# A change to a kernel

A Trainium2 kernel in raw Bass. Each change is traced through the code before it is run; then its result is given, and at the end why.

## The inputs

From the reference program:

~~~python
D_MODEL = 1024
BATCH = 1
SEQ = 256
DEPTH = 2
DN_HEADS = 8
DN_DK = 128
DN_DV = 128
DN_CONV = 4
DN_CHUNK = 64
SB_HEADS = 8
SB_DH = 64
SB_BLOCK = 128
D_FF = 3584
N_EXPERTS = 8
TOP_K = 2
MOE_BLOCK = 128
EPS = 1e-6
N_DENSE = (DEPTH + 1) // 2
N_MOE = DEPTH // 2
N_BRANCH = 2
DN_QK = DN_HEADS * DN_DK
DN_V = DN_HEADS * DN_DV
SB_W = SB_HEADS * SB_DH
_WIDTHS = (2 * DN_QK + DN_V, DN_V, DN_HEADS, DN_HEADS, SB_W, SB_W, SB_W, N_BRANCH * D_MODEL)
IN_COLS = sum(_WIDTHS)
SPLIT_AT = tuple(int(s) for s in np.cumsum(_WIDTHS)[:-1])
N_A_LAYERS = DEPTH // 2
N_B_LAYERS = DEPTH - N_A_LAYERS
D_FF_2 = 2816
RMS_EPS = 1e-6
S5_GROUP_CH = 16
S5_GROUPS = D_MODEL // S5_GROUP_CH
S5_STATE = 64
DT_MIN = 0.001
DT_MAX = 0.1
N_HEADS = 16
HEAD_DIM = D_MODEL // N_HEADS
N_KV_HEADS = 4
Q_PER_KV = N_HEADS // N_KV_HEADS
CMP_LEN = 32
CMP_STRIDE = 16
CMP_HIDDEN = 2 * HEAD_DIM
SEL_LEN = 64
SEL_TOPN = 8
WIN = 512
WIN_QB = 128
SEL_QB = 64
N_BRANCH_2 = 3
ATTN_SCALE = HEAD_DIM ** -0.5
def setup_inputs(seed=0):
    out = dict(first_inputs(seed))
    for name, value in second_inputs(seed + 1).items():
        if name != "x":
            out[name + "_2"] = value
    return out
def setup_inputs(seed=0):
    import zlib
    import numpy as np
    out = dict(_drawn_inputs(seed))
    spreads = {}
    factors = {'dn_out_norm': 4.417,
     'router_b': 4.964,
     'ffn1_norm_2': 4.886,
     'mix_norm_2': 6.028,
     'ffn2_norm_2': 5.365,
     's5_a_re_2': 64.0,
     's5_a_im_2': 2.705,
     's5_log_dt_2': 2.775,
     's5_b_re_2': 3.764,
     's5_b_im_2': 3.806,
     's5_c_re_2': 3.769,
     's5_c_im_2': 3.762,
     'kv_norm_2': 8.0,
     'k_norm_cmp_2': 36.566,
     'k_norm_slc_2': 8.0,
     'k_norm_win_2': 8.0,
     'cmp_pos_k_2': 8.0,
     'q_norm_2': 8.0,
     'cmp_pos_v_2': 8.0}
    for name, (base, spread) in spreads.items():
        noise = np.random.default_rng([zlib.crc32(name.encode()), seed]).standard_normal(out[name].shape)
        drawn = base * np.exp(spread * noise) if base else spread * noise
        out[name] = __import__('jax').numpy.asarray(drawn.astype(out[name].dtype))
    for name, factor in factors.items():
        out[name] = (out[name] * factor).astype(out[name].dtype)
    return out
~~~

## The kernel

This version passes the check below. Parts that the changes do not touch are left out, as marked.

~~~python
from contextlib import ExitStack
import concourse.bass as bass
from concourse import mybir
import numpy as np
F32 = mybir.dt.float32
U32 = mybir.dt.uint32
F32R = mybir.dt.float32r
ALU = mybir.AluOpType
ACT = mybir.ActivationFunctionType
AX = mybir.AxisListType.X
P = 128
TOK = 256
NT = TOK // P
D = 1024
KT = D // P
# ... lines 16 to 19 left out
EXPERTS = 8
BLK1 = FF1 // 256
# ... lines 22 to 24 left out
QH = 16
# ... lines 26 to 28 left out
RING = 6
UNIT = 2048
TWO_PI = 2 * np.pi
def columns(spec):
    at, out = 0, {}
    for name, width in spec:
        out[name] = at
        at += width
    out["width"] = at
    return out
CC = columns([("ident", 128), ("ones", 128), ("half_ones", 128), ("upper", 128), ("lower_strict", 128),
              ("key_after", 128), ("level0_lower", 128), ("level", 7 * 128), ("stick_mask", 384), ("iota", 8),
              ("cmp_add", NT * NCMP), ("cmp_mul", NT * NCMP), ("onehot", 511)])
PC = columns([("c", 8), ("ada_b", 96), ("norm_mix", 16), ("norm_ffn", 16), ("conv_w", 192), ("dn_out_norm", 2),
              ("dt_bias", 32), ("a_log", 32), ("final_norm", 8), ("router_b", 16), ("ffn1_norm", 16),
              ("mix_norm", 16), ("ffn2_norm", 16), ("s5_d", 8), ("kv_norm", 8), ("k_norm_cmp", 1),
# ... lines 45 to 55 stand in the diff
FINAL_NORM = 4
def program(nc, A):
    ctx = ExitStack()
    with ctx:
        def sb(name, cols, dt=F32):
            return ctx.enter_context(nc.sbuf_tensor(name, [P, cols], dt))
        sems = {}
        def sem(name):
            if name not in sems:
                sems[name] = ctx.enter_context(nc.semaphore(name))
            return sems[name]
        ATTENTION = dict(attn_vector=("kv_sq", "cmp_src", "kv_ms", "k_normed", "bias_tab", "kc_sq", "kc_ms", "q_sq", "q_ms", "cmp_arg", "cmp_p"),
                         attn_tensor=("kv_sum", "kv_vt", "bias_ps", "hid_ps", "cmp_ps", "kc_sum", "gate_logits", "q_sum", "cmp_logits", "cmp_pt"),
                         attn_scalar=("kv_rs", "hid", "kc_rs", "gate_exp", "q_rs", "cmp_exp"))
        def event(name):
            for group, names in ATTENTION.items():
                if name in names:
                    return sem(group), names.index(name) + 1
        def at(name, count, stage=0, total=None):
            return sem(name), stage * (TOTAL[name] if total is None else total) + count
        with ExitStack() as plain:
            ring = [plain.enter_context(nc.sbuf_tensor(f"ring{r}", [P, UNIT], F32)) for r in range(RING)]
        ring_low = [sb(f"ring_low{r}", UNIT, F32R) for r in range(RING)]
        X = sb("x", KT * TOK)
        CON = sb("constants", CC["width"])
        PAR = sb("parameters", PC["width"])
        WORK = 28160
        HB, FSB, FGB = WORK, WORK + 2048, WORK + 3072
        with nc.sbuf_tensor("before_gathered", [P, 8192], F32), nc.sbuf_tensor("gathered", [P, 8192], F32) as GATHERED:
            pass
        with nc.sbuf_tensor("big", [P, WORK], F32) as BIG, nc.sbuf_tensor("tail", [P, 4096], F32) as TAIL:
            pass
        PARTS = sb("parts", WORK, F32R)
        TAIL_PARTS = sb("tail_parts", 4096, F32R)
        H = TAIL[:, 0:KT * TOK]
        FS = TAIL[:, 2048:3072]
        FG = TAIL[:, 3072:4096]
        RS = sb("inverse_rms", TOK)
# ... lines 94 to 99 stand in the diff
        PS = ctx.enter_context(nc.psum_tensor("banks", [P, 8 * 512], F32))
        bank = [PS[:, b * 512:(b + 1) * 512] for b in range(8)]
        def view(t, off, dims, p0=0, pn=P):
            if t is BIG and off >= WORK:
                t, off = TAIL, off - WORK
            a = t if isinstance(t, bass.AP) else t[:, :]
            row = a.ap[0][0]
            return bass.AP(tensor=a.tensor, offset=a.offset + p0 * row + off, ap=[[row, pn]] + dims)
        def con(name, width=128, extra=0, p0=0, pn=P):
            return CON[p0:p0 + pn, CC[name] + extra:CC[name] + extra + width]
        def par(name, width, extra=0, p0=0, pn=P):
            return PAR[p0:p0 + pn, PC[name] + extra:PC[name] + extra + width]
        ident = con("ident")
        ones = con("ones")
        half_ones = con("half_ones")
        upper = con("upper")
        PROJ, CONV, SC = 0, 15360, 21504
        Z_, SBQ, SBK, SBV, GATES = 24 * TOK, 32 * TOK, 36 * TOK, 40 * TOK, 44 * TOK
        SLOT = dict(A=0, B=2048, C=4096, D=SC, E=SC + 2048, F=SC + 4096)
# ... lines 119 to 126 left out
        ACC = 0
# ... lines 128 to 136 left out
        def big(off, width, p0=0, pn=P):
            if off >= WORK:
                return TAIL[p0:p0 + pn, off - WORK:off - WORK + width]
            return BIG[p0:p0 + pn, off:off + width]
# ... lines 141 to 148 left out
        ROOM = ROOM_MIX = (SLOT["E"], SLOT["D"], SLOT["F"])
# ... lines 150 to 155 left out
        SPLITS, SPLIT_BLOCKS = {}, {}
        splits = blocks_before = 0
        for name, count in (("w_in0", 0), ("ffn", BLK1), ("w_in1", 0), ("ffn1_0", BLK2), ("ffn2_0", BLK2), ("ffn1_1", BLK2),
                            ("ffn2_1", BLK2)):
            SPLITS[name], SPLIT_BLOCKS[name] = splits, blocks_before
            splits += 3 * count if count else PROJECTIONS
            blocks_before += count
        INPUTS = {name: i for i, name in enumerate(SPLITS)}
# ... lines 164 to 167 left out
        MOE = UN["moe"]
        XHL = ((22528, 23552), (26624, WORK))
        XSLOT = (XW, XW + UNIT, XW + 2 * UNIT, SEL)
        def w1_at(b):
            return 3 * b - 1 if b else 0
        def w2_at(b):
            return 3 * b + 4 if b + 1 < BLK1 else 3 * BLK1 - 1
        def slot_at(q):
            return XSLOT[q % 4]
        def loop_rounds(blocks):
# ... lines 178 to 183 stand in the diff
            ins.then_inc(sem(name), 1)
            eng.wait_ge(sem(name), steps[name])
        stage_no = {}
# ... lines 187 to 192 left out
        def _(sp):
            sp.dma_start(PAR[:, :], A["par"]).then_inc(sem("inputs"), 16)
            sp.dma_start(CON[:, :], A["con"]).then_inc(sem("inputs"), 16)
# ... lines 196 to 214 stand in the diff
                    q = 2 + 3 * (BLK1 * e + b)
                    here = MOE + 3 * BLK1 * e
                    if e + 1 < EXPERTS or b + 1 < BLK1:
                        nxt = here + w1_at(b + 1) if b + 1 < BLK1 else here + 3 * BLK1
                        pair_half(q, i, nxt, 0)
                        pair_half(q + 1, i, nxt, 1)
                    else:
# ... lines 222 to 228 stand in the diff
                expert_units(i, 0)
                expert_units(i, 1)
            expert_units(0, EXPERTS - 2)
            expert_units(0, EXPERTS - 1)
            rest = MOE + 3 * BLK1 * EXPERTS
# ... lines 234 to 248 stand in the diff
            sp.wait_ge(sem("stored"), 64)
        @stage.tensor
        def _(pe):
            def arrived(n, more=0):
                pe.wait_ge(sem(f"loaded{n % RING}"), more * 16 + 16 * (n // RING + 1))
            def tile(n, k):
                return ring[n % RING][:, k * P:(k + 1) * P]
            def cols_unit(n, dst, kt=KT, tiles=2, src=H, rounds=0, width=TOK, src_off=0, normed=None):
                arrived(n, rounds)
                for t in range(tiles):
                    for k in range(kt):
                        if normed is not None and t == 0:
                            pe.wait_ge(*at("normed", k + 1, normed))
                        mm = pe.matmul(dst(t), tile(n, k * tiles + t),
                                       src[:, src_off + k * width:src_off + (k + 1) * width],
                                       start=(k == 0), stop=(k == kt - 1))
                mm.then_inc(sem("unit_done"), 1)
            def half(b, t):
                return bank[b][:, t * TOK:(t + 1) * TOK]
            def norm(i, b):
                for t in range(KT):
                    if t % 2 == 0:
# ... lines 271 to 287 stand in the diff
                return pe.matmul(o, low, in_high, start=False, stop=stop, **kw)
            def cols_split(n, dst, room, first=None):
                for t in range(2):
                    for k in range(KT):
                        if first is not None and t == 0 and k % 2 == 0:
                            pe.wait_ge(*at("h_low", k // 2 + 1, INPUTS[first]))
                        c = (k * 2 + t) * P
                        mm = product(dst(t), parts(w_high(room, n) + c, P), ring_low[n % RING][:, c:c + P],
                                     parts(h_high(room) + k * TOK, TOK), parts(HB + k * TOK, TOK), k == 0, k == KT - 1)
                mm.then_inc(sem("unit_done"), 1)
            def project(l):
                for k in range(KT):
                    pe.wait_ge(*at("normed", k + 1, 2 * l))
                    for n in range(NT):
                        mm = pe.matmul(bank[6][:, n * 16:n * 16 + 16], H[:, k * TOK + n * P:k * TOK + (n + 1) * P],
                                       par("w_ba", 16, l * 128 + k * 16), start=(k == 0 and n == 0), stop=(k == KT - 1),
# ... lines 304 to 306 left out
                with pe.Fori(0, PROJECTIONS // RING) as i:
                    for u in range(RING):
                        pe.wait_ge(sem("evac"), l * 30 + i * RING + u + 1)
                        pe.wait_ge(sem("w_low"), i * RING + (SPLITS[f"w_in{l}"] + u + 1))
# ... lines 311 to 313 left out
            def delta(l):
# ... lines 315 to 325 left out
                pe.matmul(bank[4][:, 16:32], ones, SM[:, 64:80], start=True, stop=True).then_inc(sem("cum"), 1)
# ... lines 327 to 443 left out
            def down(n, par2, first=False, rounds=0):
# ... lines 445 to 450 left out
                mm.then_inc(sem("unit_done"), 1)
            def slots_up(i, q, k_half, block, xh, xl):
# ... lines 453 to 460 left out
                mm.then_inc(sem("unit_done"), 1)
            def slots_down(i, q, block, b, acc):
# ... lines 463 to 472 left out
                mm.then_inc(sem("unit_done"), 1)
# ... lines 474 to 504 left out
            def dense_up(i, q, block):
# ... lines 506 to 513 left out
                mm.then_inc(sem("unit_done"), 2)
# ... lines 515 to 533 left out
            def ffn_split(name, blocks, base, room):
                n, sp0, b0 = UN[name], SPLITS[name], SPLIT_BLOCKS[name]
                def step(p, i=0):
                    which, b = unit_role(p)
                    if p == 3 * blocks - 1:
                        which, b = 2, blocks - 1
                    elif which == 2 and p > 4:
                        b = b - 1
                    r = (n + p) % RING
                    pe.wait_ge(sem("w_low"), i * RING + (sp0 + p + 1))
                    if which < 2:
                        if b > 1:
                            pe.wait_ge(sem("gated"), i * 2 + (base + b - 1))
                        cols_split(n + p, lambda t: half(2 * (b % 2) + which, t), room, name if p == 0 else None)
                    else:
                        pe.wait_ge(sem("g_low"), i * 2 + (b0 + b + 1))
                        def out(o, f):
                            c = (f * KT + o) * P
                            g = (b % 2) * 512 + f * TOK
                            return product(half(4 + o // 2, o % 2), parts(w_high(room, n + p) + c, P),
# ... lines 554 to 559 stand in the diff
                                if o % 2 and o < KT - 1:
                                    mm.then_inc(sem("bank_out"), 1)
                        else:
                            for f in range(2):
                                for o in range(KT):
                                    mm = out(o, f)
                        mm.then_inc(sem("unit_done"), 1)
                for p in range(5):
                    step(p)
                with pe.Fori(0, loop_rounds(blocks)) as i:
                    for p in range(5, 11):
                        step(p, i)
# ... lines 572 to 582 stand in the diff
                combine(l)
                norm(2 * l + 1, 7)
                if l == 0:
                    ffn_split("ffn", BLK1, 0, ROOM)
# ... lines 587 to 593 left out
                for n in range(NT):
                    for k in range(KT):
                        mm = pe.matmul(bank[0][:, n * 8:n * 8 + 8], H[:, k * TOK + n * P:k * TOK + (n + 1) * P],
                                       par("router_w", 8, k * 8), start=(k == 0), stop=(k == KT - 1))
# ... lines 598 to 605 left out
                pe.matmul(bank[5][:, 128:256], ones, upper, start=True, stop=True).then_inc(sem("places"), 1)
# ... lines 607 to 793 left out
        def _(ve):
            def lk(ins):
                link(ve, "vector_step", ins)
            def tt(out, a, b, op):
                return ve.tensor_tensor(out, a, b, op)
            def norm_v(i, scale_off, shift, dst=None, split=None, room=ROOM):
                dst = H if dst is None else dst
                def h_low(c):
# ... lines 802 to 804 left out
                    tt(parts(HB + c * 512, 512), H[:, c * 512:(c + 1) * 512], parts(h_high(room) + c * 512, 512).bitcast(F32),
                       ALU.subtract).then_inc(sem("h_low"), 1)
                if split is not None:
                    w_low(UN[split], SPLITS[split] + 1, room)
                if i in SUMMED:
                    ve.wait_ge(*at("norm_rs", 1, SUMMED.index(i)))
                for t in range(KT):
                    w = NSC[:, t:t + 1] if scale_off is None else par(scale_off[0], 1, scale_off[1] + t)
                    ve.scalar_tensor_tensor(dst[:, t * TOK:(t + 1) * TOK], X[:, t * TOK:(t + 1) * TOK], w, RS[:, :],
# ... lines 814 to 816 left out
                if split is not None:
                    h_low(3)
                    w_low(UN[split] + 1, SPLITS[split] + 2, room)
            def w_low(n, count, room, i=0):
                ve.wait_ge(sem("w_high"), i * RING + count)
# ... lines 822 to 828 stand in the diff
                    g = (b % 2) * 512
                    if which == 1:
                        ve.wait_ge(sem("silu"), i * 2 + (base + b + 1))
                        ve.wait_ge(sem("unit_done"), i * RING + (n + p + 1))
                        tt(FG[:, g:g + 512], FS[:, g:g + 512], bank[2 * (b % 2) + 1][:, :], ALU.mult)\
                            .then_inc(sem("gated"), 1)
                    if p + 2 < 3 * blocks:
                        w_low(n + p + 2, sp0 + p + 3, room, i)
                    if which == 1:
# ... lines 838 to 843 stand in the diff
                    for p in range(5, 11):
                        step(p, i)
                for p in range(5 + 6 * loop_rounds(blocks), 3 * blocks - 1):
                    step(p)
            def slots_low(i, q):
                ve.wait_ge(sem("x_high"), i * 84 + (q + 1))
                r = (MOE + q) % RING
                tt(ring_low[r][:, :], ring[r][:, :], parts(slot_at(q), UNIT).bitcast(F32), ALU.subtract).then_inc(sem("x_low"), 1)
            def slots_in_low(i, e):
                ve.wait_ge(sem("xh_high"), i * 2 + (e + 1))
                xh, xl = XHL[e % 2]
                tt(parts(xl, 1024), GATHERED[:, bass.ds(i * 2048 + e * 1024, 1024)], parts(xh, 1024).bitcast(F32), ALU.subtract)\
                    .then_inc(sem("xh_low"), 1)
            def slots_gate(i, q, block):
                g = block % 2 * 512
                ve.wait_ge(sem("silu"), i * 28 + (BLK1 + block + 1))
                ve.wait_ge(sem("unit_done"), i * 84 + (MOE + q + 1))
                tt(FG[:, g:g + TOK], FS[:, g:g + TOK], bank[block % 2][:, TOK:2 * TOK], ALU.mult).then_inc(sem("gated"), 1)
            def slots_expert_v(i, e):
# ... lines 863 to 881 left out
                ve.wait_ge(sem("unit_done"), i * 84 + (MOE + last + 1))
# ... lines 883 to 896 left out
            def dense_gate(i, q, block):
                g = block % 2 * 512
                ve.wait_ge(sem("silu"), i * 28 + (BLK1 + block + 1))
                ve.wait_ge(sem("unit_done"), i * 84 + (MOE + q + 1))
                tt(FG[:, g:g + 512], FS[:, g:g + 512], bank[2 * (block % 2) + 1][:, :], ALU.mult).then_inc(sem("gated"), 1)
            def dense_expert_v(i, e):
# ... lines 903 to 907 left out
                ve.wait_ge(sem("unit_done"), i * 84 + (MOE + last + 1))
# ... lines 909 to 916 left out
            def experts_dense_v():
                ve.memset(GATHERED[:, :], 0.0)
                dense_gate(0, 1, 0)
                with ve.Fori(0, EXPERTS // 2 - 1) as i:
# ... lines 921 to 925 left out
            ve.wait_ge(sem("c_act"), 1)
            def weigh(u, done, rounds):
                ve.wait_ge(sem(f"loaded{u}"), rounds * 16 + 16 * (done // RING + 1))
                if not (isinstance(rounds, int) and done < 2):
                    ve.wait_ge(sem("unit_done"), rounds * RING + (done - 1))
                for k in range(KT):
# ... lines 932 to 948 stand in the diff
                    ve.wait_ge(*at("bank_out", b + 1, stage))
                else:
                    ve.wait_ge(sem("unit_done"), UN[name] + 3 * blocks)
            def mod(l, part, t=0, w=8):
                return MOD[:, l * 48 + part * 8 + t:l * 48 + part * 8 + t + w]
            for l in range(LAYERS):
                lk(ve.scalar_tensor_tensor(NSC[:, :], mod(l, 1), 1.0, par("norm_mix", 8, l * 8), ALU.add, ALU.mult))
                name = f"w_in{l}"
                norm_v(norms, None, True, split=name, room=ROOM_MIX)
# ... lines 958 to 963 stand in the diff
                    else:
                        ve.wait_ge(sem("conv_tap"), i * 4 + (l * 12 + j))
                    for t in range(KT):
                        x0 = i * 2048 + (PROJ + t * TOK)
                        y0 = i * 2048 + (CONV + t * TOK)
                        wj = PAR[:, bass.ds(i * 32 + (PC["conv_w"] + l * 96 + t * 4 + 3 - j), 1)]
                        if j == 0:
                            ins = ve.tensor_scalar(BIG[:, bass.ds(y0, TOK)], BIG[:, bass.ds(x0, TOK)], wj, None, ALU.mult)
                        else:
# ... lines 973 to 986 stand in the diff
                lk(ve.reciprocal(SM[:, 0:16], SM[:, 0:16]))
                lk(tt(view(SM, 16, [[8, 2], [1, 8]]), view(bank[6], 8, [[16, 2], [1, 8]]),
                      view(PAR, PC["dt_bias"] + l * 16, [[8, 2], [1, 8]]), ALU.add))
# ... lines 990 to 993 left out
                tt(view(BIG, SLOT["A"], [[P, 16], [1, P]]), view(CON, CC["upper"], [[0, 16], [1, P]]),
# ... lines 995 to 1051 left out
                lk(ve.tensor_copy(big(SLOT["A"], 512), bank[0][:, :]))
                lk(ve.tensor_copy(big(SLOT["A"] + 512, 512), bank[1][:, :]))
# ... lines 1054 to 1059 left out
                lk(ve.tensor_copy(big(SLOT["A"] + 1024, 512), bank[6][:, :]))
                lk(ve.tensor_copy(big(SLOT["A"] + 1536, 512), bank[7][:, :]))
# ... lines 1062 to 1089 left out
                n = UN[f"up{l}"]
                for b in range(4):
                    ve.wait_ge(sem("unit_done"), n + b + 1)
                    tt(big(SLOT["D"] + b * 512, 512), bank[b][:, :], big(GATES + b * 512, 512), ALU.mult)
                ve.wait_ge(sem("unit_done"), n + 6)
# ... lines 1095 to 1098 left out
                n = UN[f"w_out{l}"]
                for t in range(KT):
                    ve.wait_ge(sem("unit_done"), n + t // 2 + 1)
                    ins = ve.scalar_tensor_tensor(X[:, t * TOK:(t + 1) * TOK], bank[t // 2][:, (t % 2) * TOK:(t % 2 + 1) * TOK],
                                                  mod(l, 2, t, 1), X[:, t * TOK:(t + 1) * TOK], ALU.mult, ALU.add)
                    if t % 2:
                        ins.then_inc(sem("x_new"), 1)
                lk(ve.scalar_tensor_tensor(NSC[:, :], mod(l, 4), 1.0, par("norm_ffn", 8, l * 8), ALU.add, ALU.mult))
# ... lines 1107 to 1113 stand in the diff
                                                      mod(l, 5, t, 1), X[:, t * TOK:(t + 1) * TOK], ALU.mult, ALU.add)
                        if t % 2:
                            ins.then_inc(sem("x_new"), 1)
                    continue
                ve.wait_ge(sem("logits"), 1)
                lk(tt(SM[:, 0:16], bank[0][:, 0:16], par("router_b", 16), ALU.add))
# ... lines 1120 to 1179 left out
                for b in range(4):
# ... lines 1181 to 1185 left out
                    ins.then_inc(sem("x_new"), 1)
# ... lines 1187 to 1189 left out
            def ffn2(name, l, last=False):
                nonlocal norms, done_blocks
                which = name[:4] + "_norm"
                room = ROOM2.get(name, ROOM)
# ... lines 1194 to 1197 left out
                for b in range(4):
                    x_ready(b, name, BLK2, 1 + ("ffn1_0", "ffn2_0", "ffn1_1", "ffn2_1").index(name))
                    ve.scalar_tensor_tensor(X[:, b * 512:(b + 1) * 512], bank[4 + b][:, :], 0.5, X[:, b * 512:(b + 1) * 512],
                                            ALU.mult, ALU.add).then_inc(sem("result" if last else "x_new"), 1)
# ... lines 1202 to 1307 left out
            for b in range(4):
                ve.wait_ge(sem("glu_sig"), b + 1)
                lk(tt(big(SLOT["D"] + b * 512, 512), big(SLOT["D"] + b * 512, 512), big(YB + b * 512, 512), ALU.mult))
                tt(X[:, b * 512:(b + 1) * 512], X[:, b * 512:(b + 1) * 512], big(SLOT["D"] + b * 512, 512), ALU.add)\
                    .then_inc(sem("x_new"), 1)
# ... lines 1313 to 1315 left out
            for u in range(6):
                ve.wait_ge(sem("unit_done"), UN["kv"] + u + 1)
# ... lines 1318 to 1373 left out
            for u in range(4):
                ve.wait_ge(sem("unit_done"), UN["q"] + u + 1)
# ... lines 1376 to 1449 left out
            for b in range(4):
                ve.wait_ge(sem("unit_done"), UN["w_o"] + b + 1)
                tt(X[:, b * 512:(b + 1) * 512], X[:, b * 512:(b + 1) * 512], bank[b][:, :], ALU.add).then_inc(sem("x_new"), 1)
            ffn2("ffn2_1", 1, last=True)
        @stage.scalar
        def _(se):
            act = se.activation
            def lk(ins):
                link(se, "scalar_step", ins)
            def w_hi(n, room, i=0):
                se.wait_ge(sem(f"loaded{n % RING}"), i * 16 + 16 * (n // RING + 1))
                se.wait_ge(sem("unit_done"), i * RING + (n - 1))
                act(parts(w_high(room, n), UNIT), ring[n % RING][:, :], ACT.Copy).then_inc(sem("w_high"), 1)
            def ffn_split_s(name, blocks, base, room):
                n, b0 = UN[name], SPLIT_BLOCKS[name]
                def step(p, i=0):
                    which, b = unit_role(p)
                    g = (b % 2) * 512
                    if p + 2 < 3 * blocks:
                        w_hi(n + p + 2, room, i)
                    if which == 0:
                        se.wait_ge(sem("unit_done"), i * RING + (n + p + 1))
                        if b > 1:
                            se.wait_ge(sem("g_low"), i * 2 + (b0 + b - 1))
                        act(FS[:, g:g + 512], bank[2 * (b % 2)][:, :], ACT.Silu).then_inc(sem("silu"), 1)
                    if which == 1:
                        se.wait_ge(sem("gated"), i * 2 + (base + b + 1))
                        act(parts(FSB + g, 512), FG[:, g:g + 512], ACT.Copy).then_inc(sem("g_high"), 1)
# ... lines 1478 to 1484 left out
            def norm_s(i, shift=None, split=None, room=ROOM):
# ... lines 1486 to 1489 left out
                if i in SUMMED:
                    se.preload_act_table_set("natural_log_exp_and_others")
                    for c in range(4):
                        if i in UPDATED:
                            se.wait_ge(*at("x_new", c + 1, UPDATED.index(i)))
# ... lines 1495 to 1499 left out
                if i in SUMMED:
                    se.wait_ge(*at("norm_sum", 1, SUMMED.index(i)))
                    lk(act(LNB[:, :], bank[NORM_BANK[i]][:, 0:TOK], ACT.Ln, bias=EPSB[:, 0:1], scale=1 / D))
                    act(RS[:, :], LNB[:, :], ACT.Exp, scale=-0.5).then_inc(sem("norm_rs"), 1)
                for t in range(KT):
                    if shift is not None:
                        l, part = shift
                        se.wait_ge(sem("norm_scaled"), counts["scaled"] + t + 1)
                        act(H[:, t * TOK:(t + 1) * TOK], H[:, t * TOK:(t + 1) * TOK], ACT.Identity,
                            bias=MOD[:, l * 48 + part * 8 + t:l * 48 + part * 8 + t + 1]).then_inc(sem("normed"), 1)
                    if split is not None and t % 2:
                        c = t // 2
                        se.wait_ge(*at("normed", t + 1, i))
                        act(parts(h_high(room) + c * 512, 512), H[:, c * 512:(c + 1) * 512], ACT.Copy).then_inc(sem("h_high"), 1)
# ... lines 1514 to 1516 left out
            def slots_high(i, q):
                r = (MOE + q) % RING
                se.wait_ge(sem(f"loaded{r}"), i * (14 * 16) + 16 * ((MOE + q) // RING + 1))
                if q >= 4:
                    se.wait_ge(sem("unit_done"), i * 84 + (MOE + q - 3))
                act(parts(slot_at(q), UNIT), ring[r][:, :], ACT.Copy).then_inc(sem("x_high"), 1)
# ... lines 1523 to 1525 left out
            def expert_silu(i, q, block, width):
                g = block % 2 * 512
                se.wait_ge(sem("unit_done"), i * 84 + (MOE + q + 1))
                se.wait_ge(sem("gated"), i * 28 + (BLK1 + block - 1))
                src = bank[block % 2][:, 0:TOK] if width == TOK else bank[2 * (block % 2)][:, :]
                act(FS[:, g:g + width], src, ACT.Silu).then_inc(sem("silu"), 1)
            def slots_expert_s(i, e):
                units = 3 * BLK1 * EXPERTS
                for b in range(BLK1):
# ... lines 1535 to 1541 left out
                    act(turned(FSB, b), bank[6 + b % 2][:, 0:TOK], ACT.Copy).then_inc(sem("x_turned_high"), 1)
# ... lines 1543 to 1546 left out
                    if q + 5 < units:
                        slots_high(i, q + 5)
            def experts_slots_s():
# ... lines 1550 to 1554 left out
                with se.Fori(0, EXPERTS // 2 - 1) as i:
# ... lines 1556 to 1559 left out
            def experts_dense_s():
                expert_silu(0, 1, 0, 512)
                with se.Fori(0, EXPERTS // 2 - 1) as i:
                    for block in range(2 * BLK1):
                        expert_silu(i, 3 + 3 * block, block + 1, 512)
                for block in range((EXPERTS - 2) * BLK1, EXPERTS * BLK1 - 1):
# ... lines 1566 to 1572 stand in the diff
                name = f"w_in{l}"
                norm_s(norms, (l, 0), split=name, room=ROOM_MIX)
                norms += 1
                def evacuate(p, dst):
                    i, u = (0, p) if isinstance(p, int) else p
                    if isinstance(p, tuple) or p + 2 < PROJECTIONS:
                        w_hi(UN[name] + u + 2, ROOM_MIX, i)
                    se.wait_ge(sem("unit_done"), i * RING + (UN[name] + u + 1))
                    act(dst, bank[u % RING][:, :], ACT.Copy).then_inc(sem("evac"), 1)
                def silus(i):
                    se.wait_ge(sem("conv_tap"), i * 4 + (l * 12 + 4))
                    c = BIG[:, bass.ds(i * 2048 + CONV, 2048)]
                    act(c, c, ACT.Silu)
                with se.Fori(0, 2) as i:
                    for u in range(RING):
                        evacuate((i, u), BIG[:, bass.ds(i * 3072 + (PROJ + u * 512), 512)])
                with se.Fori(0, 2) as i:
# ... lines 1590 to 1682 left out
            def ffn2(name):
                nonlocal norms, done_blocks
                room = ROOM2.get(name, ROOM)
# ... lines 1686 to 1689 left out
            act(SM[:, 0:32], par("log_dt", 32), ACT.Exp).then_inc(sem("s5_dt"), 1)
# ... lines 1691 to 1701 left out
            for u in range(4):
                se.wait_ge(sem("unit_done"), UN["glu"] + u + 1)
# ... lines 1704 to 1761 left out
        @stage.gpsimd
        def _(po):
            def lk(ins):
# ... lines 1765 to 1770 stand in the diff
                stage_end(po, "po")
                for s in range(6):
# ... lines 1773 to 1775 left out
                        po.tensor_tensor(view(BIG, LTS[s % 2] + q * 512, [[P, 4], [1, P]]), view(BIG, SLOT["C"] + q * 512, [[P, 4], [1, P]]),
                                         view(CON, CC["level"] + (s + 1) * P, [[0, 4], [1, P]]), ALU.mult).then_inc(sem("level_mask"), 1)
                stage_end(po, "po")
# ... lines 1779 to 1784 stand in the diff
            po.wait_ge(*at("x_new", 4, UPDATED.index(FINAL_NORM)))
            for i, name in enumerate(("b_re", "b_im", "c_re", "c_im")):
                po.dma_start(big(S5P + i * 512, 512), A[name]).then_inc(sem("s5_here"), 16)
# ... lines 1788 to 1824 left out
            for i, name in enumerate(("w1_k", "w1_v")):
                po.dma_start(big(W1 + i * 4096, 4096), A[name]).then_inc(sem("w1_here"), 16)
# ... lines 1827 to 1834 left out
def laid_out(inputs):
# ... lines 1836 to 1848 left out
    wall = np.empty((NUNITS, P, UNIT), np.float32)
    at = 0
# ... lines 1851 to 1893 left out
    par = np.zeros((P, PC["width"]), np.float32)
# ... lines 1895 to 1923 left out
    def first(w):
# ... lines 1925 to 1960 left out
def build(nc):
    A = {}
    for name, shape in (("wall", (NUNITS, P, UNIT)), ("par", (P, PC["width"])), ("con", (P, CC["width"])), ("x", (P, 2048)),
                        ("b_re", (P, 512)), ("b_im", (P, 512)), ("c_re", (P, 512)), ("c_im", (P, 512)),
                        ("w1_k", (P, 4096)), ("w1_v", (P, 4096))):
        A[name] = nc.dram_tensor(f"in_{name}", shape, F32, kind="ExternalInput").ap()
    A["tab"] = nc.dram_tensor("bias_table", (QH, 384), F32, kind="Internal").ap()
    A["out"] = nc.dram_tensor("out", (P, 2048), F32, kind="ExternalOutput").ap()
# ... lines 1969 to 1978 left out
~~~

## The check

Each version is built for the chip and then run in the instruction-level simulator with its race detector on. The run must end, and the outputs must be finite and agree with the reference within bounds. A version can fail by a data race, a semaphore race, a deadlock, NaN or inf, wrong values, a read of memory that it has not written, or a refusal by the build. The simulator fills memory that was never written with NaN and refuses most reads of bytes that still belong to an earlier tile. The race detector takes semaphore waits and drains, with what follows from them, as order. Queue order serves between TensorE's matmuls and transposes, except in the row-tile case below; on another engine it does not order a compute instruction's write after an earlier compute instruction's read, whatever the distance. It also counts as data races, when nothing orders them, two engines on one PSUM bank and 32-partition quadrant, reads included; two matmuls from different row tiles of one tiling mode into one bank and quadrant; and two Pool instructions in which different Q7 cores both read or both write the same 16 partitions, the cores being counted from each operand's start partition. A wait on an engine's compute instruction covers its earlier compute instructions. Most reads of SBUF or PSUM bytes last written under another tensor's name are refused, padding included.

## Change 1, to the kernel above

~~~diff
--- before.py
+++ after.py
@@ -45,11 +45,13 @@
               ("k_norm_slc", 1), ("k_norm_win", 1), ("q_norm", 1), ("a_re", 32), ("a_im", 32), ("log_dt", 32),
               ("pos_k", 32), ("pos_v", 32), ("w_ba", 256), ("router_w", 64), ("w_gate", 384), ("w2_k", 128),
               ("w2_v", 128), ("rel_bias", 16)])
-UN = columns([("ada0", 24), ("ada1", 24), ("w_in0", 30), ("up0", 6), ("w_out0", 4), ("ffn", 3 * BLK1),
+LATER = 40
+FIRST = 8
+UN = columns([("ada0", FIRST), ("w_in0", 30), ("up0", 6), ("w_out0", 4), ("ffn", 3 * BLK1),
               ("w_in1", 30), ("up1", 6), ("w_out1", 4), ("moe", 3 * BLK1 * EXPERTS),
               ("ffn1_0", 3 * BLK2), ("glu", 4), ("ffn2_0", 3 * BLK2), ("kv", 6), ("ffn1_1", 3 * BLK2),
               ("q", 4), ("w_o", 4), ("ffn2_1", 3 * BLK2)])
-NUNITS = UN["width"]
+NUNITS = UN["width"] + LATER
 TOTAL = dict(norm_sq=4, norm_sum=1, norm_rs=1, normed=8, x_new=4, ba=4, h_low=4, h_high=4, bank_out=3)
 SUMMED = (0, 1, 2, 3, 4, 5, 6, 7, 8, 10, 11)
 UPDATED = (1, 2, 3, 4, 6, 7, 8, 10, 11)
@@ -94,6 +96,7 @@
         LNB = sb("log_mean_square", TOK)
         EPSB = sb("epsilon", 2)
         MOD = sb("modulation", 96)
+        ADA_C = sb("silu_c", 8)
         NSC = sb("norm_scale", 8)
         SM = sb("small", 1280)
         SMU = sb("small_idx", 32, U32)
@@ -178,6 +181,23 @@
             return (blocks - 3) // 2
         tab_dram = A["tab"]
         HID = (6 * 512, 7 * 512 + 384)
+        MIX_UNITS = 12
+        WEIGH_OPS = 9
+        ADA_SLOTS = ((PROJ + 11264, PROJ + 13312), (0, 2048, 4096, 6144))
+        ADA_FFN = 8192
+        def ada_slot(n):
+            if n < MIX_UNITS:
+                s = 1 if n >= 10 else n % 2
+                return s, big(ADA_SLOTS[0][s], UNIT), (n // 2 + 1 if s == 0 else n // 2 + 1 if n < 10 else n - 4)
+            m = n - MIX_UNITS
+            s = m % 4
+            return s, big(ADA_SLOTS[1][s], UNIT), (5, 7, 0, 0)[s] + m // 4 + 1
+        def ada_sum(n):
+            if n >= MIX_UNITS:
+                return big(ADA_FFN + (n - MIX_UNITS) * TOK, TOK)
+            if n >= 6:
+                return big(FSB + 512 + (n - 6) * TOK, TOK)
+            return (big(27648, TOK), big(27904, TOK), RS[:, :], LNB[:, :], SM[:, 960:960 + TOK], big(FSB, TOK))[n]
         steps = {}
         def link(eng, name, ins):
             steps[name] = steps.get(name, 0) + 1
@@ -196,19 +216,22 @@
             sp.dma_start(X[:, :], A["x"]).then_inc(sem("inputs"), 16)
             for r in range(RING):
                 sp.dma_start(ring[r][:, :], A["wall"][r]).then_inc(sem(f"loaded{r}"), 16)
+            for n in range(RING, 2 * RING):
+                sp.wait_ge(sem("unit_done"), n - RING + 1)
+                sp.dma_start(ring[n % RING][:, :], A["wall"][n if n < FIRST else n + LATER]).then_inc(sem(f"loaded{n % RING}"), 16)
             whole = MOE // RING
-            with sp.Fori(1, whole) as m:
+            with sp.Fori(2, whole) as m:
                 for r in range(RING):
                     sp.wait_ge(sem("unit_done"), m * RING + (r + 1 - RING))
-                    sp.dma_start(ring[r][:, :], A["wall"][m * RING + r]).then_inc(sem(f"loaded{r}"), 16)
+                    sp.dma_start(ring[r][:, :], A["wall"][m * RING + (r + LATER)]).then_inc(sem(f"loaded{r}"), 16)
             for n in range(whole * RING, MOE):
                 sp.wait_ge(sem("unit_done"), n - RING + 1)
-                sp.dma_start(ring[n % RING][:, :], A["wall"][n]).then_inc(sem(f"loaded{n % RING}"), 16)
+                sp.dma_start(ring[n % RING][:, :], A["wall"][n + LATER]).then_inc(sem(f"loaded{n % RING}"), 16)
             def pair_half(q, i, unit, k_half):
                 r = (MOE + q) % RING
                 sp.wait_ge(sem("unit_done"), i * 84 + (MOE + q - RING + 1))
                 sp.dma_start(view(ring[r], 0, [[1024, 2], [1, 1024]]),
-                             A["wall"][bass.ds(i * 84 + unit, 2), :, k_half * 1024:(k_half + 1) * 1024]
+                             A["wall"][bass.ds(i * 84 + (unit + LATER), 2), :, k_half * 1024:(k_half + 1) * 1024]
                              .rearrange("u p c -> p u c")).then_inc(sem(f"loaded{r}"), 16)
             def expert_units(i, e):
                 for b in range(BLK1):
@@ -222,7 +245,7 @@
                         q -= 2
                     r = (MOE + q + 2) % RING
                     sp.wait_ge(sem("unit_done"), i * 84 + (MOE + q + 2 - RING + 1))
-                    sp.dma_start(ring[r][:, :], A["wall"][i * 84 + (here + w2_at(b))]).then_inc(sem(f"loaded{r}"), 16)
+                    sp.dma_start(ring[r][:, :], A["wall"][i * 84 + (here + w2_at(b) + LATER)]).then_inc(sem(f"loaded{r}"), 16)
             pair_half(0, 0, MOE, 0)
             pair_half(1, 0, MOE, 1)
             with sp.Fori(0, EXPERTS // 2 - 1) as i:
@@ -234,15 +257,16 @@
             first = -(-rest // RING)
             for n in range(rest, first * RING):
                 sp.wait_ge(sem("unit_done"), n - RING + 1)
-                sp.dma_start(ring[n % RING][:, :], A["wall"][n]).then_inc(sem(f"loaded{n % RING}"), 16)
-            whole = NUNITS // RING
+                sp.dma_start(ring[n % RING][:, :], A["wall"][n + LATER]).then_inc(sem(f"loaded{n % RING}"), 16)
+            units = UN["width"]
+            whole = units // RING
             with sp.Fori(first, whole) as m:
                 for r in range(RING):
                     sp.wait_ge(sem("unit_done"), m * RING + (r + 1 - RING))
-                    sp.dma_start(ring[r][:, :], A["wall"][m * RING + r]).then_inc(sem(f"loaded{r}"), 16)
-            for n in range(whole * RING, NUNITS):
+                    sp.dma_start(ring[r][:, :], A["wall"][m * RING + (r + LATER)]).then_inc(sem(f"loaded{r}"), 16)
+            for n in range(whole * RING, units):
                 sp.wait_ge(sem("unit_done"), n - RING + 1)
-                sp.dma_start(ring[n % RING][:, :], A["wall"][n]).then_inc(sem(f"loaded{n % RING}"), 16)
+                sp.dma_start(ring[n % RING][:, :], A["wall"][n + LATER]).then_inc(sem(f"loaded{n % RING}"), 16)
             for b in range(4):
                 sp.wait_ge(sem("result"), b + 1)
                 sp.dma_start(A["out"][:, b * 512:(b + 1) * 512], X[:, b * 512:(b + 1) * 512]).then_inc(sem("stored"), 16)
@@ -271,17 +295,22 @@
                         pe.wait_ge(*at("norm_sq", t // 2 + 1, SUMMED.index(i)))
                     mm = pe.matmul(half(b, 0), ones, big(SQ0 + t * TOK, TOK), start=(t == 0), stop=(t == KT - 1))
                 mm.then_inc(sem("norm_sum"), 1)
-            def ada(l):
-                with pe.Fori(0, 4) as i:
-                    for u in range(RING):
-                        n = UN[f"ada{l}"] + u
-                        pe.wait_ge(sem("weighted"), i * (RING * KT) + (n + 1) * KT)
-                        for t in range(2):
-                            for chain in range(2):
-                                mm = pe.matmul(PS[:, bass.ds(i * 12 + (l * 48 + 2 * u + t), 1)],
-                                               big(ACC + (2 * (u % 2) + chain) * TOK + t * P, P), ones[:, 0:1],
-                                               start=(chain == 0), stop=(chain == 1))
-                        mm.then_inc(sem("unit_done"), 1)
+            def ada():
+                for n in range(FIRST):
+                    pe.wait_ge(sem("weighted"), (n + 1) * KT)
+                    for t in range(2):
+                        for chain in range(2):
+                            mm = pe.matmul(bank[0][:, 2 * n + t:2 * n + t + 1],
+                                           big(ACC + (2 * (n % 2) + chain) * TOK + t * P, P), ones[:, 0:1],
+                                           start=(chain == 0), stop=(chain == 1))
+                    mm.then_inc(sem("unit_done"), 1)
+            def ada_later(first, count, o, col):
+                pe.wait_ge(sem("ada_weighed"), (first + count) * WEIGH_OPS)
+                for n in range(count):
+                    for t in range(2):
+                        c = col + 2 * n + t
+                        mm = pe.matmul(o[:, c:c + 1], ada_sum(first + n)[:, t * P:(t + 1) * P], ones[:, 0:1], start=True, stop=True)
+                mm.then_inc(sem("ada_summed"), 1)
             def product(o, high, low, in_high, in_low, start, stop, **kw):
                 pe.matmul(o, high, in_high, start=start, stop=False, **kw)
                 pe.matmul(o, high, in_low, start=False, stop=False, **kw)
@@ -554,6 +583,8 @@
                                            ring_low[r][:, c:c + P], parts(FSB + g, TOK), parts(FGB + g, TOK),
                                            p == 4 and f == 0 and o % 2 == 0, True, skip_group_check=True)
                         if p == 3 * blocks - 1:
+                            if name == "ffn":
+                                ada_later(MIX_UNITS, 12, bank[1], 0)
                             for o in range(KT):
                                 out(o, 0)
                                 mm = out(o, 1)
@@ -572,11 +603,14 @@
                 for p in range(5 + 6 * loop_rounds(blocks), 3 * blocks):
                     step(p)
             pe.wait_ge(sem("inputs"), 48)
-            ada(0)
-            ada(1)
+            ada()
             for l in range(LAYERS):
                 norm(2 * l, 0 if l else 7)
+                if l:
+                    ada_later(24, 16, bank[7], 0)
                 project(l)
+                if l == 0:
+                    ada_later(0, MIX_UNITS, bank[7], 64)
                 stage_end(pe, "pe")
                 delta(l)
                 stick(l)
@@ -822,7 +856,7 @@
                 r = n % RING
                 tt(ring_low[r][:, :], ring[r][:, :], parts(w_high(room, n), UNIT).bitcast(F32), ALU.subtract)\
                     .then_inc(sem("w_low"), 1)
-            def ffn_split_v(name, blocks, base, room):
+            def ffn_split_v(name, blocks, base, room, beside=None):
                 n, sp0, b0 = UN[name], SPLITS[name], SPLIT_BLOCKS[name]
                 def step(p, i=0):
                     which, b = unit_role(p)
@@ -838,6 +872,11 @@
                         ve.wait_ge(sem("g_high"), i * 2 + (b0 + b + 1))
                         tt(parts(FGB + g, 512), FG[:, g:g + 512], parts(FSB + g, 512).bitcast(F32), ALU.subtract)\
                             .then_inc(sem("g_low"), 1)
+                if name == "ffn":
+                    for p in range(3 * blocks - 1):
+                        step(p)
+                        beside(p)
+                    return
                 for p in range(5):
                     step(p)
                 with ve.Fori(0, loop_rounds(blocks)) as i:
@@ -932,17 +971,38 @@
                     acc = big(ACC + (2 * (u % 2) + k % 2) * TOK, TOK)
                     w = ring[u][:, k * TOK:(k + 1) * TOK]
                     if k < 2:
-                        ve.tensor_scalar(acc, w, SM[:, k:k + 1], None, ALU.mult).then_inc(sem("weighted"), 1)
+                        ve.tensor_scalar(acc, w, ADA_C[:, k:k + 1], None, ALU.mult).then_inc(sem("weighted"), 1)
                     else:
                         ve.wait_ge(sem("weighted"), rounds * (RING * KT) + (done * KT + k - 1))
-                        ve.scalar_tensor_tensor(acc, w, SM[:, k:k + 1], acc, ALU.mult, ALU.add).then_inc(sem("weighted"), 1)
-            for u in range(RING):
-                weigh(u, u, 0)
-            with ve.Fori(0, 7) as i:
-                for u in range(RING):
-                    weigh(u, RING + u, i)
-            ve.wait_ge(sem("unit_done"), UN["ada1"] + 24)
-            lk(ve.tensor_tensor(MOD[:, :], PS[:, 0:96], par("ada_b", 96), ALU.add))
+                        ve.scalar_tensor_tensor(acc, w, ADA_C[:, k:k + 1], acc, ALU.mult, ALU.add).then_inc(sem("weighted"), 1)
+            for u in range(FIRST):
+                weigh(u % RING, u, 0)
+            ve.wait_ge(sem("unit_done"), FIRST)
+            lk(ve.tensor_tensor(MOD[:, 0:2 * FIRST], bank[0][:, 0:2 * FIRST], par("ada_b", 2 * FIRST), ALU.add))
+            def weigh_later(n):
+                s, w, loads = ada_slot(n)
+                ve.wait_ge(sem(f"ada_loaded{s}"), 16 * loads)
+                done = n * WEIGH_OPS
+                acc = (ada_sum(n), big(FSB + TOK, TOK) if n < MIX_UNITS else big(ADA_FFN + 28 * TOK, TOK))
+                for k in range(KT):
+                    if k < 2:
+                        if n and k:
+                            ve.wait_ge(sem("ada_weighed"), done)
+                        ve.tensor_scalar(acc[k % 2], w[:, k * TOK:(k + 1) * TOK], ADA_C[:, k:k + 1], None, ALU.mult)\
+                            .then_inc(sem("ada_weighed"), 1)
+                    else:
+                        ve.wait_ge(sem("ada_weighed"), done + k - 1)
+                        ve.scalar_tensor_tensor(acc[k % 2], w[:, k * TOK:(k + 1) * TOK], ADA_C[:, k:k + 1], acc[k % 2],
+                                                ALU.mult, ALU.add).then_inc(sem("ada_weighed"), 1)
+                ve.wait_ge(sem("ada_weighed"), done + KT)
+                tt(acc[0], acc[0], acc[1], ALU.add).then_inc(sem("ada_weighed"), 1)
+            def mod_later(times, o, first, width):
+                ve.wait_ge(sem("ada_summed"), times)
+                lk(tt(MOD[:, first:first + width], o, par("ada_b", width, first), ALU.add))
+            FFN_WEIGHS = dict(zip([1, 2, 3, 4, 5, 6] + [p for p in range(7, 39) if (p - 5) % 3 != 1], range(MIX_UNITS, LATER)))
+            def weigh_beside(p):
+                if p in FFN_WEIGHS:
+                    weigh_later(FFN_WEIGHS[p])
             norms = 0
             def x_ready(b, name, blocks, stage):
                 if b < 3:
@@ -958,6 +1018,8 @@
                 norms += 1
                 for p in range(2, 8):
                     w_low(UN[name] + p, SPLITS[name] + p + 1, ROOM_MIX)
+                    if l == 0:
+                        weigh_later(p - 2)
                 def tap(i, j):
                     if j == 0:
                         ve.wait_ge(sem("evac"), i * 4 + (l * 30 + 6 + 4))
@@ -973,14 +1035,28 @@
                             ins = ve.scalar_tensor_tensor(BIG[:, bass.ds(y0 + j, TOK - j)], BIG[:, bass.ds(x0, TOK - j)], wj,
                                                           BIG[:, bass.ds(y0 + j, TOK - j)], ALU.mult, ALU.add)
                     ins.then_inc(sem("conv_tap"), 1)
-                with ve.Fori(0, 3) as i:
-                    for u in range(RING):
-                        w_low(UN[name] + 8 + u, SPLITS[name] + 9 + u, ROOM_MIX, i)
-                        if u % 3 < 2:
-                            tap(i, u // 3 * 2 + u % 3)
+                if l == 0:
+                    for i in range(3):
+                        for u in range(RING):
+                            p = 8 + i * RING + u
+                            w_low(UN[name] + p, SPLITS[name] + p + 1, ROOM_MIX)
+                            if u % 3 < 2:
+                                tap(i, u // 3 * 2 + u % 3)
+                            else:
+                                weigh_later(6 + 2 * i + u // 3)
+                else:
+                    with ve.Fori(0, 3) as i:
+                        for u in range(RING):
+                            w_low(UN[name] + 8 + u, SPLITS[name] + 9 + u, ROOM_MIX, i)
+                            if u % 3 < 2:
+                                tap(i, u // 3 * 2 + u % 3)
                 for p in range(26, PROJECTIONS):
                     w_low(UN[name] + p, SPLITS[name] + p + 1, ROOM_MIX)
                 stage_end(ve, "ve")
+                if l == 0:
+                    mod_later(1, bank[7][:, 64:88], 16, 24)
+                else:
+                    mod_later(3, bank[7][:, 0:32], 64, 32)
                 tt(big(SLOT["D"], 4096), big(CONV, 4096), big(CONV, 4096), ALU.mult).then_inc(sem("qk_sq"), 1)
                 ve.wait_ge(*at("beta_exp", 1, l, 1))
                 lk(ve.tensor_scalar(SM[:, 0:16], SM[:, 0:16], 1.0, None, ALU.add))
@@ -1107,7 +1183,8 @@
                 norm_v(norms, None, True, split="ffn" if l == 0 else None)
                 norms += 1
                 if l == 0:
-                    ffn_split_v("ffn", BLK1, 0, ROOM)
+                    ffn_split_v("ffn", BLK1, 0, ROOM, weigh_beside)
+                    mod_later(2, bank[1][:, 0:24], 40, 24)
                     for t in range(KT):
                         x_ready(t // 2, "ffn", BLK1, 0)
                         ins = ve.scalar_tensor_tensor(X[:, t * TOK:(t + 1) * TOK], bank[4 + t // 2][:, (t % 2) * TOK:(t % 2 + 1) * TOK],
@@ -1566,7 +1643,7 @@
                     expert_silu(0, 3 + 3 * block, block + 1, 512)
             se.wait_ge(sem("eps_set"), 1)
             se.wait_ge(sem("inputs"), 48)
-            act(SM[:, 0:8], par("c", 8), ACT.Silu).then_inc(sem("c_act"), 1)
+            act(ADA_C[:, :], par("c", 8), ACT.Silu).then_inc(sem("c_act"), 1)
             se.nop().then_inc(sem("evac"), 6)
             norms = 0
             for l in range(LAYERS):
@@ -1765,6 +1842,15 @@
                 link(po, "pool_step", ins)
             po.memset(EPSB[:, 0:1], EPS)
             po.memset(EPSB[:, 1:2], float(-0.5 * np.log(P))).then_inc(sem("eps_set"), 1)
+            def ada_load(n):
+                s, w, _ = ada_slot(n)
+                po.dma_start(w, A["wall"][FIRST + n]).then_inc(sem(f"ada_loaded{s}"), 16)
+            for n in range(MIX_UNITS):
+                if n < 2:
+                    po.wait_ge(sem("unit_done"), FIRST)
+                else:
+                    po.wait_ge(sem("ada_weighed"), (n if n > 9 else n - 1) * WEIGH_OPS)
+                ada_load(n)
             for l in range(LAYERS):
                 stage_end(po, "po")
                 stage_end(po, "po")
@@ -1779,6 +1865,13 @@
                 stage_end(po, "po")
                 stage_end(po, "po")
                 stage_end(po, "po")
+                if l == 0:
+                    for n in range(MIX_UNITS, LATER):
+                        if n < MIX_UNITS + 4:
+                            po.wait_ge(*at("x_new", 4, UPDATED.index(1)))
+                        else:
+                            po.wait_ge(sem("ada_weighed"), (n - 3) * WEIGH_OPS)
+                        ada_load(n)
             stage_end(po, "po")
             stage_end(po, "po")
             stage_end(po, "po")
~~~

### Trace

1. Hunks in order.
- `UN`: "ada0" shrinks from 24 to 8 units and "ada1" goes. `LATER` = 40, and `NUNITS = UN["width"] + LATER`.
- `ADA_C` added, 8 columns.
- `ada_slot` and `ada_sum` place 40 later weight units and their sums.
- SP: wall indices get `+ LATER`. Units 6..11 are peeled, and the loop starts at 2.
- PE: `ada()` into bank 0 columns 0..15. `ada_later` into bank 7 (64..87), bank 1 (0..23), bank 7 (0..31), with `ada_weighed` and `ada_summed`.
- DVE: `ffn_split_v` unrolled for "ffn", `weigh_later`, `mod_later`, and the layer-0 taps unrolled.
- ACT: silu(c) into `ADA_C`.
- Pool: DMAs into `ada_slot` with `ada_loaded0..3`.

2. Unit numbering. BLK1 = 14 and BLK2 = 11. w_in0 starts at 8, ffn at 48, w_in1 at 90, MOE = 8+40+42+40 = 130, and rest = 130+336 = 466. The tail is 33+4+33+6+33+4+4+33 = 150, so the width is 616 and NUNITS is 656. The old count was 48+608 = 656, so the wall is unchanged. Unit 8 reads wall[48], the old first w_in0 unit. Closed.

3. SP trips. The peeled units are 6, 7 (wall 6, 7) and 8..11 (wall 48..51), waiting for `unit_done` 1..6. `Fori(2, 21)` covers 12..125; the next loop covers 126..129. After the experts, first = 78: units 466, 467, then m = 78..101 (468..611), then 612..615. The pair and w2 indices both gain 40. No unit is missed or loaded twice.

4. Does the shift by 40 break ring residues or room parity? Printed uses are `n % RING`, `(MOE + q) % RING`, and loop steps of 6 or 84 units, all residue-safe. `w_high(room, n)` is left out. Its writer waits for `unit_done` n-1, so units through n-2 are done, which suits alternation by parity. A shift of 40 keeps parity. The evacuation bank is `bank[u % RING]`, with local u. Nothing printed breaks.

5. First eight units. `weigh(u % RING, u, 0)`: for u = 6, ring 0 waits loaded0 ≥ 32 and uses accumulators 0 and 1; PE uses n % 2 = 0. For u = 7, ring 1 pairs with n % 2 = 1. Reuse waits `unit_done` done-1, so unit done-2 is finished. Each PE column starts with chain 0 and adds chain 1. A later start clears bits, not data, as the Trainium skill's PSUM page says. DVE reads bank 0 after `unit_done` 8. PE's first projection into bank 0 needs `h_low`, from a later DVE instruction. Ordered.

6. Modulation coverage. Columns 0..15 are parts 0 and 1 of layer 0, used by norm 0. Later 0..11 give 16..39, later 12..23 give 40..63, and later 24..39 give 64..95. The first set precedes w_out and norm 1. The second precedes the ffn residual (part 5, column 40) and layer 1's parts 0 and 1. The third precedes layer 1's part 2. ACT's biases follow `norm_scaled`, an increment of DVE after the write.

7. Mix-stage load slots. n = 0, 2, 4, 6, 8 use slot 0, loads 1..5. n = 1, 3, 5, 7, 9 use slot 1, loads 1..5; n = 10, 11 give loads 6, 7. Pool waits: n = 2 needs 9, n = 9 needs 72, n = 10 needs 90, n = 11 needs 99. Each previous slot reader is done. Each slot's DMAs are thus serial, so the warning about two DMAs sharing one semaphore does not bite.

8. Are those slots also projection outputs? Gates occupy 11264..15360, units 22..29. Slot 0 is overwritten from unit 22 (11264+). `w_low(22)` comes at i=2, u=2, after weighs 8 and 9 (i=1). PE waits on `w_low`, which covers earlier DVE work, and ACT evacuates after PE. Slot 1 (13312) is overwritten from unit 26. Weigh 11 comes after `w_low(25)` and before `w_low(26)`. This closes exactly, and explains the use of slot 1 for 10 and 11.

9. Accumulation. n = 0 increments 1..9. k = 2 waits 1 (k=0 done), k = 3 waits 2, k = 7 waits 6; the add waits 8. At n = 1, k = 1 waits 9, so the shared second accumulator has been read by the add. n = 11 ends at 108, PE's first wait. n = 12, k = 1 waits 108; n = 39 ends at 360, PE's third wait. `acc` parses as a pair whose second element is conditional.

10. Sum buffers. n = 2 overwrites `RS`, which `norm_v` read on the same engine. Queue order does not order that write. But load 2 waits `ada_weighed` 9, which covers the norm reads, and DVE waits that load. Closed. `LNB` (n=3) was last read by ACT before `norm_rs`, which DVE awaited. n = 4 ends at SM column 1216 of 1280. n = 5 and 6..11 lie in TAIL, the last ending at 4096, with the second accumulator at FSB+256. Columns 27648 and 27904 lie past slot F's end, 27648. Each sum is written and read through the same F32 name. Silu of c no longer sits in SM, so SM's reuse does not harm the later weighs.

11. PE's first `ada_later` writes bank 7 before its `stage_end`. ACT's read of that bank for norm 0 precedes `norm_rs`, hence `normed` and PE's projection. DVE reads the bank before incrementing `qk_sq`. Whether delta writes bank 7 before an ordering wait stands in left-out lines.

12. FFN stage. Keys 1..6 plus 7..38 without multiples of 3 give 6+22 = 28 entries: p=1 → n=12, p=14 → n=23, p=38 → n=39. Slots are 0..8192, sums 8192..15360, second accumulator 15360..15616. Loads: n=12 is slot 0's 6th, n=13 slot 1's 8th, n=14 and 15 the first of slots 2 and 3. Load n = 16 waits 117 (n through 12), n = 39 waits 324. No circular wait: DVE always finishes n-4 first. The first four wait for `x_new` 4, after w_out is consumed. DVE's first writes to the sum area follow the loads, hence its own older reads.

13. Unrolled FFN: p = 0..40, the old union of 0..4, 5..34 and 35..40. Step 41 remains PE's. At p = 41 PE has waited for block 13's `g_low`, so DVE's block-12 read of bank 1 is finished. `ada_summed` 2 then releases DVE's read of bank 1; PE moves to banks 4..7. No collision.

14. Layer 1. norm(2) uses bank 0, and its four `norm_sq` waits follow `x_new`, so DVE's read of bank 7 for the residual is done before the third sums are written there. Sums 24..39 at 11264..15360 are read before project(1), whose evacuations follow PE order. `SQ0` is left out: an overlap with these sums or with load slots would matter. ACC = 0..1024 was already live beside norm 0, which argues only against that small overlap.

15. Space. Ring 12288 + X 2048 + CON 2755 (with 15 compressed positions) + PAR 1622 + parts 28160 + tail 4096 + small tensors 1930 + 8 = 52907 columns = 211628 bytes, against about 208 KiB (about 212,800). That leaves about 1,200 bytes. It fits, with a small margin. The new matmuls take fp32 SBUF operands, with the ones column moving, and write fp32 PSUM. The DMAs do not touch PSUM.

16. Unrolled taps: i = 2 waits evac 18, units through 11, already projected. `weigh_later` calls are 0..5 for p = 2..7 and 6..11 in the three rounds, so every load has one consumer and Pool reaches its `stage_end`.

17. No fault follows from the printed lines. The riskiest new access is the DMA traffic through the gate area, closed by DVE's order of `weigh_later` before `w_low(22)` and `w_low(26)`. The residual risk is `SQ0` and delta's early use of bank 7. The forecast is a pass.

Verdict before the run: it passes the check (chance of passing: 77 in 100).

### Result

The version passed the check. It also gave the right result on a Trainium2 chip.

## Why change 1 passed

A near version failed with a data race:

~~~text
RaceCondition: Single-core race (core 0)
WRITE(big) without proper synchronization with prior op WRITE(big) that updates ada_loaded1 to 80, but this WRITE only waited on ada_loaded1 >= 64. Both are SDMA packets (numbered per (queue, engine) ring, over the whole run, in the order their producers registered them): prior is packets on SWDGE queue 0 (qPoolDynamic) engines 0,1,2,3,4,5,6,7,8,9,10,11,12,13,14,15 (#9 on engine 0); current is packets on SWDGE queue 0 (qPoolDynamic) engines 0,1,2,3,4,5,6,7,8,9,10,11,12,13,14,15 (#10 on engine 0): same ring (engine 0), but no packet from #9 up to (not including) #10 carries DMB or WB, and a bit [cut]
[cut]
~~~

From that version to this one:

~~~diff
--- before.py
+++ after.py
@@ -611,5 +611,5 @@
                 project(l)
                 if l == 0:
-                    ada_later(0, MIX_UNITS, bank[6], 64)
+                    ada_later(0, MIX_UNITS, bank[7], 64)
                 stage_end(pe, "pe")
                 delta(l)
@@ -1055,5 +1055,5 @@
                 stage_end(ve, "ve")
                 if l == 0:
-                    mod_later(1, bank[6][:, 64:88], 16, 24)
+                    mod_later(1, bank[7][:, 64:88], 16, 24)
                 else:
                     mod_later(3, bank[7][:, 0:32], 64, 32)
@@ -1850,5 +1850,5 @@
                     po.wait_ge(sem("unit_done"), FIRST)
                 else:
-                    po.wait_ge(sem("ada_weighed"), (n if n > 10 else n - 1) * WEIGH_OPS)
+                    po.wait_ge(sem("ada_weighed"), (n if n > 9 else n - 1) * WEIGH_OPS)
                 ada_load(n)
             for l in range(LAYERS):
~~~

The change could most easily have broken at Pool's load 10. `ada_slot` puts n = 0 to 9 in alternating slots, but `s = 1 if n >= 10` sends 10 and 11 to slot 1, where 9 already is. For loads 2 to 9, waiting `(n - 1) * WEIGH_OPS` frees load n-2. Load 10 must follow load 9, so `(n if n > 9 else n - 1)` makes it wait 90. Weigh 9 reaches that only after `ada_loaded1` was at least 80, so load 9 has landed and been read.

The near version's `n > 10` made load 10 wait only 81, the end of weigh 8. The newest slot-1 wait this covers is weigh 7's, at 64. The message says the same: a prior write to `big` that takes `ada_loaded1` to 80, and a write that has waited only for 64. The other lines that differ move the first later sums from bank 6 to bank 7; the message names only DMA writes to `big`, so they play no part in this fault. Both DMAs sit on one Pool queue, and the Trainium skill says same-queue DMAs are not ordered in completion. The overlap is thus a real chip hazard, though that version's chip behaviour is not run.

The gate area holds too: weigh 9 precedes `w_low` for unit 22, and weigh 11 precedes it for unit 26. The deciding rule, from the message and the skill: one queue does not order two DMAs' writes to the same bytes; here load 9's full completion count, behind load 10, does.

The trace in hindsight. The forecast was right. Step 7 decided it: it gave loads 10 and 11 as slot 1's sixth and seventh, and their waits as 90 and 99, which recount correctly. Step 4 on `w_high`, step 11 on delta's use of bank 7 and step 14 on `SQ0` rested on left-out lines. The simulator run settles that no race appears there, and the chip run gave the right result. Step 17 named the gate-area order as riskiest; the near version shows that the load 9 to load 10 wait was at least as fragile, and step 7 had closed it.

To carry over. When a change streams DMAs through slots whose rotation breaks at some index, check at that index that the issue wait covers the consumer of the previous load into the same slot, since one queue does not order two DMAs' writes.
